# A change to a kernel

A Trainium2 kernel in raw Bass. Each change is traced through the code before it is run; then its result is given, and at the end why.

## The inputs

From the reference program:

~~~python
D_MODEL = 1024
BATCH = 1
SEQ = 1024
DEPTH = 2
DEC_BATCH = 8
DEC_SEQ = 4
PAST_LEN = 4096
PAGE_SIZE = 128
N_MIXERS = 2
N_ATTN_LAYERS = (DEPTH + 1) // 2
N_MLSTM_LAYERS = DEPTH // 2
N_META = 16
EPS = 1e-6
ATT_HEADS = 16
ATT_KV_HEADS = 4
ATT_GROUP = ATT_HEADS // ATT_KV_HEADS
ATT_HEAD_DIM = D_MODEL // ATT_HEADS
WINDOW = 128
ATT_BLOCK = 128
NUM_BUCKETS = 32
MAX_DISTANCE = 128
ML_HEADS = 4
ML_DK = (D_MODEL // 2) // ML_HEADS
ML_DV = D_MODEL // ML_HEADS
ML_CHUNK = 64
GATE_SOFTCAP = 15.0
D_FF = 4 * D_MODEL
kernel_name = "hybrid_swa_sink_mlstm_decoder_step"
~~~

The reference program's inputs, by name, type and shape:

~~~text
x_prompt: float32 [1, 1024, 1024]
x_sample: float32 [8, 4, 1024]
cache_k: float32 [1, 8, 128, 4, 64]
cache_v: float32 [1, 8, 128, 4, 64]
state_C: float32 [1, 8, 4, 128, 256]
state_n: float32 [1, 8, 4, 128]
state_m: float32 [1, 8, 4]
meta_tokens: float32 [16, 1024]
rel_table: float32 [32, 16]
norm_mix: float32 [2, 1024]
norm_mlp: float32 [2, 1024]
attn_w_qkv: float32 [1, 1024, 1536]
attn_q_norm: float32 [1, 64]
attn_k_norm: float32 [1, 64]
attn_sinks: float32 [1, 16]
attn_w_o: float32 [1, 1024, 1024]
mlstm_w_in: float32 [1, 1024, 3072]
mlstm_w_gate: float32 [1, 1024, 8]
mlstm_b_gate: float32 [1, 8]
mlstm_out_norm: float32 [1, 1024]
mlstm_w_out: float32 [1, 1024, 1024]
mlp_w_up: float32 [2, 1024, 4096]
mlp_w_down: float32 [2, 4096, 1024]
~~~

## The kernel

This version passes the check below. Parts that the changes do not touch are left out, as marked.

~~~python
from contextlib import ExitStack
import numpy as np
import concourse.bass as bass
from concourse import mybir
F32 = mybir.dt.float32
F32R = mybir.dt.float32r
ACT = mybir.ActivationFunctionType
ALU = mybir.AluOpType
AX = mybir.AxisListType.X
P = 128
D = 1024
KC = D // P
SEQ, META, NB, NS = 1024, 16, 8, 4
SAMPLE = NB * NS
BLK = 128
# ... lines 16 to 19 left out
TG = 358
TP = 3 * TG
# ... lines 22 to 57 left out
    for u0 in (U_MLP0, U_MLP1):
        if u0 <= u < u0 + 8 * SLICES:
            return (u - u0) % 8 >= 4
    return False
def shape_constants():
    c = {}
    c["ident"] = np.eye(P, dtype=np.float32)
    c["ones"] = np.ones((P, P), np.float32)
    two = np.zeros((P, P), np.float32)
    two[:HD, :HD] = 1.0
    two[HD:, HD:] = 1.0
    c["head_ones"] = two
    j, t = np.arange(P)[:, None], np.arange(P)[None, :]
    c["causal"] = np.where(j <= t, 0.0, NEG).astype(np.float32)
    js, ts = j[:SAMPLE], t[:, :SAMPLE]
    own = (js // NS == ts // NS) & (js <= ts)
    c["own_causal"] = np.zeros((P, SAMPLE), np.float32)
    c["own_causal"][:SAMPLE] = np.where(own, 0.0, NEG)
    c["pair"] = np.zeros((P, MH), np.float32)
    for h in range(MH):
        c["pair"][h, h] = c["pair"][32 + h, h] = 1.0
    return c
def bucket_constant():
    out = np.zeros((BUCKETS + 1, LINE), np.float32)
    exact = BUCKETS // 2
    for e in range(LINE):
        dist = 2 * BLK - 1 - e
        if 0 <= dist <= WIN:
            b = dist if dist < exact else exact + int(
                np.log(dist / exact) / np.log(MAX_DISTANCE / exact) * (BUCKETS - exact) + 1e-6)
            out[min(b, BUCKETS - 1), e] = 1.0
        else:
            out[BUCKETS, e] = NEG
    return out
def scan_constant():
    keep = np.ones((MH, TP), np.float32)
    keep[:, 0:SEQ:BLK] = 0.0
    keep[:, COL_S:COL_M:NS] = 0.0
    keep[:, COL_M] = 0.0
    return keep
CONST = shape_constants()
CONST_AT, _n = {}, 0
for _k, _v in CONST.items():
    CONST_AT[_k] = (_n, _n + _v.shape[1])
    _n += _v.shape[1]
CONST_COLS = _n
def build(nc, a, out, scratch):
    with ExitStack() as ctx:
        R0 = 16512
        R1 = R0 + 37024
        R2 = R1 + 34368
        R3 = R2 + 34368
        RAW = R3 + 34368
        WHI = RAW + 16384
        WLO = WHI + 16384
        R4 = WLO + 16384
        BUF = 4320
        RC = R4 + 4 * BUF
        def at(name, offset, shape, dt=F32):
            return nc.alloc_sbuf_tensor_at(name, shape, dt, offset=offset)
        x = at("x", R0, [P, KC, TP])
        x_tok = at("x_tok", R1, [P, TILES, D])
        h_hi = at("h_hi", R1, [P, KC, TP], F32R)
        h_lo = at("h_lo", R2, [P, KC, TP], F32R)
        act_hi = at("act_hi", R3, [P, 4, TP], F32R)
        act_lo = at("act_lo", R3 + 4 * TP * 4, [P, 4, TP], F32R)
        raw = at("raw", RAW, [P, 2, 2048])
# ... lines 125 to 130 stand in the diff
        relu_sq = at("relu_sq", R4 + 3 * BUF, [P, TP])
        head_rstd = at("head_rstd", R4 + 3 * BUF, [P, 3, TG])
        q = at("q", R3, [P, KC, TP])
        kn = at("kn", R0, [P, 2, TP])
        v_tok = at("v_tok", R0 + 8608, [P, TILES, KH * HD])
        bias = at("bias", R0 + 8608 + 9216, [P, QH, 2 * BLK])
        v_meta = at("v_meta", R0 + 8608 + 9216 + 16384, [META, KH * HD])
        vT = [at(f"vT{i}", R4 + i * BUF, [P, TP]) for i in range(2)]
        cst = at("cst", RC, [P, CONST_COLS])
        at_c = RC + (CONST_COLS * 4 + 31) // 32 * 32
        gains = at("gains", at_c, [P, 5, KC])
        qk_gain = at("qk_gain", at_c + 320, [P, 2])
        gain_rows = at("gain_rows", at_c + 352, [5 * KC, P])
        sinks = at("sinks", at_c + 160, [P, QH])
# ... lines 145 to 150 stand in the diff
        head_ones = cst[:, slice(*CONST_AT["head_ones"])]
        ps = ctx.enter_context(nc.psum_tensor("ps", [P, 8, 512], F32))
        def grp(ap):
            return ap.rearrange("p (g n) -> p g n", g=3)
        def grp1(ap):
            return ap[:, 0:COL_M].rearrange("p (g n) -> p g n", g=3)
        def rstd1(rows=slice(0, P)):
            return grp1(rstd[rows, :, :].rearrange("p g n -> p (g n)"))
        def sem(name):
            return ctx.enter_context(nc.semaphore(name))
        x_in = [sem(f"x_in{c}") for c in range(TILES)]
        ident_in, gains_in, const_in = sem("ident_in"), sem("gains_in"), sem("const_in")
        gains_t, gains_ready = sem("gains_t"), sem("gains_ready")
        xt_ready = sem("xt_ready")
        x_by_act, x_by_dve = sem("x_by_act"), sem("x_by_dve")
        raw_in = [sem("raw_in0"), sem("raw_in1")]
        w_hi_ready, w_lo_ready = sem("w_hi_ready"), sem("w_lo_ready")
        out_ready = sem("out_ready")
        out_free = sem("out_free")
        norm_sq, norm_acc, norm_summed = sem("norm_sq"), sem("norm_acc"), sem("norm_summed")
# ... lines 171 to 177 stand in the diff
        line_out = sem("line_out")
        cache_t, cache_c, stored = sem("cache_t"), sem("cache_c"), sem("stored")
        kv_out = sem("kv_out")
        raw_k8 = raw[:, :, :].rearrange("p s (k n) -> p s k n", k=8)
        raw_k4 = raw[:, :, :].rearrange("p s (k n) -> p s k n", k=4)
        raw_per = [16] * 2 + [64] * 4 + [64] * 4 + [16] * 200
        def raw_target(r):
            return sum(raw_per[r % 2:r + 1:2])
        def raw_unit(j, slot, down):
            if down:
                return raw_k4[:, slot, :, 256 * j:256 * j + 256]
            return raw_k8[:, slot, :, 128 * j:128 * j + 128]
        def unit_view(w, slot, down):
            return w[:, slot, :].rearrange("p (k n) -> p k n", k=4 if down else 8)
        def split_hi(act, slot, rslot, j, down, raw_wait, outs_wait):
            act.wait_ge(raw_in[rslot], raw_wait)
            if outs_wait is not None:
                act.wait_ge(out_ready, outs_wait)
            nc.scalar.activation(unit_view(w_hi, slot, down), raw_unit(j, rslot, down),
                                 ACT.Copy).then_inc(w_hi_ready, 1)
        def split_lo(dve, slot, rslot, j, down, hi_wait):
            dve.wait_ge(w_hi_ready, hi_wait)
            nc.vector.tensor_tensor(unit_view(w_lo, slot, down), raw_unit(j, rslot, down),
                                    unit_view(w_hi, slot, down).bitcast(F32), ALU.subtract
                                    ).then_inc(w_lo_ready, 1)
        def split_hi_static(act, u):
            if u < U_END:
                split_hi(act, u % 4, (u // 2) % 2, u % 2, is_down(u), raw_target(u // 2),
                         outs_through(u - 4) if u >= 4 else None)
        def split_lo_static(dve, u):
            if u < U_END:
                split_lo(dve, u % 4, (u // 2) % 2, u % 2, is_down(u), u + 1)
        def out_banks(n):
            return 3 * (n % 2)
        def chunk_mms(slot, k, kc, cols, bank, hi, lo, k_of, start, stop, w=TG):
            wh = w_hi[:, slot, :].rearrange("p (k n) -> p k n", k=kc)[:, k, cols]
            wl = w_lo[:, slot, :].rearrange("p (k n) -> p k n", k=kc)[:, k, cols]
            for g in range(3):
                o = ps[:, bank + g, 0:w]
                c = slice(g * w, g * w + w)
                nc.tensor.matmul(o, wh, hi[:, k_of, c], start=start, stop=False)
                nc.tensor.matmul(o, wh, lo[:, k_of, c], start=False, stop=False)
            for g in range(3):
                last = nc.tensor.matmul(ps[:, bank + g, 0:w], wl, hi[:, k_of, g * w:g * w + w],
                                        start=False, stop=stop)
            return last
        def w_block(w, slot, k, kc, cols):
            return w[:, slot, :].rearrange("p (k n) -> p k n", k=kc)[:, k, cols]
        def pass_hi(slot, k, kc, cols, bank, hi, start, width):
            for i, w in enumerate((w_hi, w_lo)):
                for g in range(3):
                    nc.tensor.matmul(ps[:, bank + g, 0:width], w_block(w, slot, k, kc, cols),
                                     hi[:, k, g * width:g * width + width], start=start and i == 0, stop=False)
        def pass_lo(slot, k, kc, cols, bank, lo, stop, width):
            for g in range(3):
                last = nc.tensor.matmul(ps[:, bank + g, 0:width], w_block(w_hi, slot, k, kc, cols),
                                        lo[:, k, g * width:g * width + width], start=False, stop=stop)
            return last
        def pe_unit(pe, u, n, hi, lo, sides=None, first_norm=None, side_at=(2, 4, 6), w=TG):
            pe.wait_ge(w_lo_ready, u + 1)
            if n >= 2:
                pe.wait_ge(out_free, n - 1)
            for k in range(KC):
                if first_norm is not None:
                    pe.wait_ge(norm_lo, KC * first_norm + k + 1)
                if sides and k in side_at:
                    sides(side_at.index(k))
                last = chunk_mms(u % 4, k, 8, slice(0, P), out_banks(n), hi, lo, k, k == 0, k == KC - 1, w)
            last.then_inc(out_ready, 1)
        def norm_cols(m):
            return slice(0, COL_M if m == 3 else TP)
        def norm_act(act, m, f, x, h_hi):
            t = norm_cols(m)
            nc.scalar.activation(h_hi[:, f, t], x[:, f, t], ACT.Copy,
# ... lines 252 to 254 left out
            nc.scalar.activation(sq[f % 2][:, t], x[:, f, t], ACT.Square).then_inc(norm_sq, 1)
        def norm_lo_dve(dve, m, f, x, h_hi, h_lo):
            dve.wait_ge(norm_hi, KC * m + f + 1)
            t = norm_cols(m)
            nc.vector.scalar_tensor_tensor(out=h_lo[:, f, t], in0=x[:, f, t], scalar=gains[:, gain_of[m], f:f + 1],
                                           in1=h_hi[:, f, t].bitcast(F32), op0=ALU.mult, op1=ALU.subtract
                                           ).then_inc(norm_lo, 1)
        def norm_acc_dve(dve, m, f):
# ... lines 263 to 265 left out
            first = sq[0] if f == 1 else acc
            t = norm_cols(m)
            nc.vector.tensor_tensor(acc[:, t], first[:, t], sq[f % 2][:, t], ALU.add).then_inc(norm_acc, 1)
        def norm_pe(pe, m, g):
# ... lines 270 to 272 left out
            w = TG1 if m == 3 else TG
            nc.tensor.matmul(ps[:, 6 + g % 2, 0:w], ones, acc[:, g * w:g * w + w], start=True, stop=True
                             ).then_inc(norm_summed, 1)
        def norm_rstd_act(act, m):
            r, w = (rstd1(), TG1) if m == 3 else (rstd[:, :, :], TG)
# ... lines 278 to 283 left out
        def times_rstd(dst, n, scale=1.0, rows=slice(0, P), w=TG):
            r = rstd[rows, :, :] if w == TG else rstd1(rows)
# ... lines 286 to 293 left out
                      (qk_gain[HD * half:HD * half + HD, 1:2], a["attn_k_norm"].rearrange("a d -> d a"))]
        for s in range(4):
            gp, ip = divmod(s, 2)
            small += [(sinks[:, 4 * s:4 * s + 4].rearrange("p (a b) -> p a b", a=2),
                       bass.AP(a["attn_sinks"].tensor, 8 * gp + 2 * ip, [[0, P], [4, 2], [1, 2]]))]
        def load_x(sp):
            for c in range(TILES):
                if c < NBLK:
                    sp.dma_start(x_tok[:, c, :], a["x_prompt"][0, c * P:c * P + P, :]).then_inc(x_in[c], 16)
                else:
                    sp.dma_start(x_tok[0:SAMPLE, c, :], a["x_sample"].rearrange("b s d -> (b s) d")
                                 ).then_inc(x_in[c], 16)
                    sp.dma_start(x_tok[SAMPLE:LAST, c, :], a["meta_tokens"]).then_inc(x_in[c], 16)
        def x_tile_wait(eng, c):
            eng.wait_ge(x_in[c], 16 if c < NBLK else 32)
        def load_pe(pe):
            pe.wait_ge(ident_in, 16)
            for c in range(TILES):
                x_tile_wait(pe, c)
                n = x_rows(c)
                for half in range(2):
                    i = 2 * c + half
                    if i >= 8:
                        pe.wait_ge((x_by_act, x_by_dve)[half], (i - 8) // 2 + 1)
                    for f in range(4):
                        last = nc.tensor.transpose(ps[:, i % 8, f * P:f * P + n],
                                                   x_tok[0:n, c, (4 * half + f) * P:(4 * half + f + 1) * P],
                                                   ident[0:n, 0:n])
                    last.then_inc(xt_ready, 1)
        def take_x(eng, c, half):
            n = x_rows(c)
            eng.wait_ge(xt_ready, 2 * c + half + 1)
            src = ps[:, (2 * c + half) % 8, :].rearrange("p (f n) -> p f n", f=4)[:, :, 0:n]
            return x[:, 4 * half:4 * half + 4, c * P:c * P + n], src
        def load_qkv(sp, r):
            w = a["attn_w_qkv"][0].rearrange("(k p) n -> p k n", p=P)
            if r >= 2:
                gp, i = (r - 2) // 2, 2 * (r % 2)
                dst = raw_k8[:, r % 2, :, :].rearrange("p k (c g d) -> p k c g d", c=2, g=2)
                for g in range(2):
                    for c in range(2):
                        c0 = gp * 512 + g * 256 + (i + c) * HD
                        sp.dma_start(dst[:, :, c, g, :], w[:, :, c0:c0 + HD]).then_inc(raw_in[r % 2], 16)
            else:
                c0 = 256 * (5 - r)
                sp.dma_start(raw_k8[:, r % 2, :, :], w[:, :, c0:c0 + 256]).then_inc(raw_in[r % 2], 16)
        def load_wo(sp, r):
            w = a["attn_w_o"][0].rearrange("(gp g i d) n -> gp g d i n", gp=2, g=2, i=4)
            c0 = 256 * (r - U_WO // 2)
            for gp in range(2):
                for g in range(2):
                    sp.dma_start(raw_k8[HD * g:HD * g + HD, r % 2, 4 * gp:4 * gp + 4, :],
                                 w[gp, g][:, :, c0:c0 + 256]).then_inc(raw_in[r % 2], 16)
        def load_cols(sp, w, r, c0):
            sp.dma_start(raw_k8[:, r % 2, :, :],
                         w.rearrange("(k p) n -> p k n", p=P)[:, :, c0:c0 + 256]).then_inc(raw_in[r % 2], 16)
        V_UNITS, K_UNITS = 2, 2
        def qk_dst(u):
            c = u - V_UNITS
            return kn[:, c, :] if c < K_UNITS else q[:, c - K_UNITS, :]
        def side_bank(s):
            return 6 + s % 2
        def qkv_side_pe(pe, u, g):
            s = 3 * u + g
            if s >= 2:
                t = s - 2
                pe.wait_ge(v_taken, t + 1) if t < 3 * V_UNITS else pe.wait_ge(qk_ln, t + 1 - 3 * V_UNITS)
# ... lines 361 to 369 stand in the diff
                for t in range(4 * g, min(4 * g + 4, TILES)):
                    n = x_rows(t)
                    last = nc.tensor.transpose(ps[0:n, side_bank(s), (t % 4) * P:(t % 4) * P + P],
                                               src[:, t * P:t * P + n], ident)
                last.then_inc(vt_ready, 1)
        def qkv_pe(pe):
            for u in range(12):
                if u == 0:
                    pe_unit(pe, u, u, h_hi, h_lo, first_norm=0)
                    for g in range(3):
# ... lines 380 to 386 stand in the diff
                act.wait_ge(qk_sum, s + 1)
                if u > V_UNITS:
                    act.wait_ge(qk_normed, s - 2)
                nc.scalar.activation(head_rstd[:, g, :], ps[:, side_bank(3 * u + g), 0:TG], ACT.Ln,
                                     scale=1.0 / HD, bias=eps[:, 0:1]).then_inc(qk_ln, 1)
                act.wait_ge(qk_ln, s + 1)
                nc.scalar.activation(head_rstd[:, g, :], head_rstd[:, g, :], ACT.Exp, scale=-0.5
                                     ).then_inc(qk_rstd, 1)
        def qkv_act(act):
            for u in range(12):
                split_hi_static(act, u + AHEAD)
                if u == 0:
# ... lines 399 to 411 stand in the diff
                if u >= V_UNITS:
                    gain = 1 if u < V_UNITS + K_UNITS else 0
                    dve.wait_ge(qk_rstd, 3 * (u - V_UNITS) + g + 1)
                    d = qk_dst(u)[:, g * TG:g * TG + TG]
                    nc.vector.scalar_tensor_tensor(out=d, in0=d, scalar=qk_gain[:, gain:gain + 1],
                                                   in1=head_rstd[:, g, :], op0=ALU.mult, op1=ALU.mult
                                                   ).then_inc(qk_normed, 1)
                else:
                    dve.wait_ge(vt_ready, 3 * u + g + 1)
                    if u == 0 and g == 0:
                        dve.wait_ge(x_saved, 16)
                        dve.wait_ge(norm_sq, KC)
                    n, tiles = (P, 4) if g < 2 else (LAST, 1)
                    nc.vector.tensor_copy(
                        v_tok[0:n, 4 * g:4 * g + tiles, u * P:(u + 1) * P],
                        ps[0:n, side_bank(3 * u + g), :].rearrange("p (t n) -> p t n", t=4)[:, 0:tiles, :]
                    ).then_inc(v_taken, 1)
        def qkv_dve(dve):
            for u in range(12):
                split_lo_static(dve, u + AHEAD)
                if u:
                    qkv_side_dve(dve, u - 1)
                dve.wait_ge(out_ready, u + 1)
# ... lines 435 to 440 stand in the diff
                for gp in range(2):
                    last = nc.tensor.transpose(ps[0:n, 6 + j, gp * P:gp * P + P], kn[:, gp, t * P:t * P + n], ident)
                last.then_inc(cache_t, 1)
        def caches_dve(dve):
            for j, (t, n) in enumerate(cache_src):
                dve.wait_ge(cache_t, j + 1)
                nc.vector.tensor_copy(tokout[j][0:n, :], ps[0:n, 6 + j, 0:256]).then_inc(cache_c, 1)
        def caches_v(sp):
            for i in range(2):
                src = a["cache_k" if i == 0 else "cache_v"][0]
                sp.dma_start(out[4 + i][0][:, 0:WIN - NS, :, :], src[:, NS:WIN, :, :]).then_inc(kv_out, 16)
            sp.wait_ge(v_taken, 6)
            sp.dma_start(out[3][0, 0].rearrange("s h d -> s (h d)"), v_tok[:, NBLK - 1, :]).then_inc(kv_out, 16)
            for b in range(NB):
                sp.dma_start(out[5][0, b, WIN - NS:WIN].rearrange("s h d -> s (h d)"),
                               v_tok[NS * b:NS * b + NS, NBLK, :]).then_inc(kv_out, 16)
        def caches_k(sp):
            sp.wait_ge(cache_c, 2)
            sp.dma_start(out[2][0, 0].rearrange("s h d -> s (h d)"), tokout[0][:, :]).then_inc(kv_out, 16)
            for b in range(NB):
                sp.dma_start(out[4][0, b, WIN - NS:WIN].rearrange("s h d -> s (h d)"),
                               tokout[1][NS * b:NS * b + NS, :]).then_inc(kv_out, 16)
        rel_ext = at("rel_ext", R4 + 2 * BUF, [BUCKETS + 1, QH])
        bucket = at("bucket", R4 + 2 * BUF + 64, [BUCKETS + 1, LINE])
        line = at("line", R0 + 35232, [QH, LINE])
        s_bias = at("s_bias", R1, [P, WIN + NS])
        line_in, line_mm, line_c = sem("line_in"), sem("line_mm"), sem("line_c")
        bias_in = sem("bias_in")
        rel_one = sem("rel_one")
        def bias_pool(pool):
            pool.dma_start(bucket[:, :], a["buckets"]).then_inc(line_in, 16)
            pool.dma_start(rel_ext[0:BUCKETS, :], a["rel_table"]).then_inc(line_in, 16)
        def line_src(base, dims):
            return bass.AP(scratch["line"].tensor, base, dims)
        def line_write(sp):
            sp.wait_ge(line_c, 1)
            sp.dma_start(scratch["line"][:, :, :], line[:, :].unsqueeze(1).to_broadcast([QH, BLK, LINE])
                         ).then_inc(line_out, 16)
        def bias_read(sp):
            sp.wait_ge(line_out, 16)
            sp.wait_ge(x_saved, 16)
            sp.wait_ge(norm_lo, KC)
            sp.wait_ge(norm_sq, KC)
            for s in range(4):
                gp, ip = divmod(s, 2)
                for par in range(2):
                    sp.dma_start(bias[:, 4 * s + 2 * par:4 * s + 2 * par + 2, :],
                                   line_src((8 * gp + 4 * par + 2 * ip) * BLK * LINE + BLK - 1,
                                            [[LINE - 1, P], [BLK * LINE, 2], [1, 2 * BLK]])
                                   ).then_inc(bias_in, 16)
# ... lines 491 to 498 stand in the diff
        o_hi = at("o_hi", R3, [P, KC, TP], F32R)
        o_lo = at("o_lo", R2, [P, KC, TP], F32R)
        s_done, s_taken, max_done = sem("s_done"), sem("s_taken"), sem("max_done")
        negm_done, logit_done, exp_done = sem("negm_done"), sem("logit_done"), sem("exp_done")
        den_done, rden_done, prob_ready = sem("den_done"), sem("rden_done"), sem("prob_ready")
# ... lines 504 to 510 stand in the diff
                return (COL_M, META), (0, None, 0), BLK, BLK + META, step
            col = BLK * (b - 1)
            if b == 1:
                return (col, BLK), (COL_M, None, META), BLK - META, 2 * BLK, step
            return (col, BLK), (col - BLK, b - 2, BLK), 0, 2 * BLK, step
        def att_scores_pe(pe, n):
            (qc, nq), (pc, _, npk), k0, k1, step = block_of(n)
            gp, ip = divmod(step, 2)
            if n >= 2:
                pe.wait_ge(s_taken, n - 1)
            for par in range(2):
                rows = slice(HD * par, HD * par + HD)
                bank = 2 * (n % 2) + par
                for i in range(2):
                    lhsT = q[rows, 4 * gp + 2 * ip + i, qc:qc + nq]
                    o = ps[0:nq, bank, 2 * BLK * i:2 * BLK * i + 2 * BLK]
                    if npk == BLK:
                        last = nc.tensor.matmul(o, lhsT, kn[rows, gp, pc:pc + 2 * BLK], start=True, stop=True)
                    else:
                        if npk:
                            nc.tensor.matmul(o[:, k0:BLK], lhsT, kn[rows, gp, pc:pc + npk],
                                             start=True, stop=True)
                        last = nc.tensor.matmul(o[:, BLK:k1], lhsT, kn[rows, gp, qc:qc + nq],
                                                start=True, stop=True)
            last.then_inc(s_done, 1)
        def att_transpose_pe(pe, n):
            (qc, nq), (pc, _, npk), k0, k1, step = block_of(n)
            pe.wait_ge(prob_ready, n + 1)
            if n >= 1:
                pe.wait_ge(pT_ready, n)
            for k in range(4):
                bank = 4 + k // 2
                for part, (c0, nk) in enumerate(((k0, npk), (BLK, nq))):
                    if nk:
                        o = ps[0:nk, bank, (k % 2) * 2 * BLK + part * BLK:][:, 0:nq]
                        last = nc.tensor.transpose(o, prob[p_buf(n)][0:nq, k, c0:c0 + nk],
                                                   ident[0:nq, 0:nq])
            last.then_inc(t_done, 1)
        def att_values_pe(pe, n):
            (qc, nq), (pc, pt, npk), k0, k1, step = block_of(n)
            b = n % TILES
            gp, ip = divmod(step, 2)
            pe.wait_ge(pT_ready, n + 1)
            if n >= 2:
                pe.wait_ge(o_taken, n - 1)
            for par in range(2):
                cols = slice((2 * gp + par) * HD, (2 * gp + par) * HD + HD)
                for i in range(2):
                    k = 2 * par + i
                    o = ps[HD * par:HD * par + HD, 6 + n % 2, BLK * i:BLK * i + nq]
                    if npk:
                        v = v_tok[:, pt, cols] if pt is not None else v_meta[:, cols]
                        nc.tensor.matmul(o, v, probT[0:npk, k, 0, 0:nq], start=True, stop=False)
                    v = v_tok[:, b - 1, cols] if b else v_meta[:, cols]
                    last = nc.tensor.matmul(o, v, probT[0:nq, k, 1, 0:nq], start=npk == 0, stop=True)
            last.then_inc(pv_done, 1)
        def att_pe(pe):
            pe.wait_ge(vmeta_done, 1)
            pe.wait_ge(v_taken, 6)
            for n in range(NG + LAG):
                if n == 2:
                    for g in range(3):
                        qkv_side_pe(pe, 11, g)
                if n == LAG:
                    pe.wait_ge(qk_ln, 30)
                if n >= LAG:
                    att_transpose_pe(pe, n - LAG)
                if n < NG:
                    att_scores_pe(pe, n)
                if n >= LAG:
                    att_values_pe(pe, n - LAG)
        def att_softmax_dve(dve, n):
            (qc, nq), (pc, _, npk), k0, k1, step = block_of(n)
            b3 = p_buf(n)
            st = stat[0:nq, b3, :, :]
# ... lines 586 to 593 stand in the diff
            pr = prob[b3][0:nq, :, k0:k1]
            nc.vector.scalar_tensor_tensor(out=pr, in0=src[:, :, k0:k1], scalar=HD ** -0.5,
                                           in1=bias[0:nq, 4 * step:4 * step + 4, k0:k1],
                                           op0=ALU.mult, op1=ALU.add).then_inc(s_taken, 1)
            dve.wait_ge(s_taken, n + 1)
            nc.vector.tensor_reduce(st[:, 0, :], pr, AX, ALU.max).then_inc(max_done, 1)
            dve.wait_ge(max_done, n + 1)
            nc.vector.scalar_tensor_tensor(out=st[:, 1, :], in0=st[:, 0, :], scalar=-1.0,
                                           in1=nsinks[0:nq, 4 * step:4 * step + 4],
                                           op0=ALU.mult, op1=ALU.min).then_inc(negm_done, 1)
            dve.wait_ge(negm_done, n + 1)
            nc.vector.tensor_tensor(st[:, 2, :], sinks[0:nq, 4 * step:4 * step + 4], st[:, 1, :], ALU.add
                                    ).then_inc(logit_done, 1)
        def att_exp_act(act, n):
            (qc, nq), (pc, _, npk), k0, k1, step = block_of(n)
            b3 = p_buf(n)
            st = stat[0:nq, b3, :, :]
            act.wait_ge(logit_done, n + 1)
            for k in range(4):
                pr = prob[b3][0:nq, k, k0:k1]
                nc.scalar.activation(pr, pr, ACT.Exp, bias=st[:, 1, k:k + 1], accum_out=st[:, 3, k:k + 1])
            nc.scalar.activation(esink[0:nq, b3, :], st[:, 2, :], ACT.Exp).then_inc(exp_done, 1)
        def att_den_dve(dve, n):
            nq = block_of(n)[0][1]
            b3 = p_buf(n)
            st = stat[0:nq, b3, :, :]
            dve.wait_ge(exp_done, n + 1)
            nc.vector.tensor_tensor(st[:, 3, :], st[:, 3, :], esink[0:nq, b3, :], ALU.add).then_inc(den_done, 1)
            dve.wait_ge(den_done, n + 1)
            nc.vector.reciprocal(st[:, 4, :], st[:, 3, :]).then_inc(rden_done, 1)
        def att_scale_pool(pool, n):
            (qc, nq), (pc, _, npk), k0, k1, step = block_of(n)
            b3 = p_buf(n)
            pool.wait_ge(rden_done, n + 1)
            pr = prob[b3][0:nq, :, k0:k1]
            nc.gpsimd.tensor_tensor(pr, pr, stat[0:nq, b3, 4, :].unsqueeze(2).to_broadcast([nq, 4, k1 - k0]),
                                    ALU.mult).then_inc(prob_ready, 1)
        def att_pT_act(act, n):
            (qc, nq), (pc, _, npk), k0, k1, step = block_of(n)
            act.wait_ge(t_done, n + 1)
            if n >= 1:
                act.wait_ge(pv_done, n)
            else:
                act.wait_ge(qk_normed, 30)
            src = ps[:, 4:6, :].rearrange("p b (i c s) -> p (b i) c s", i=2, c=2)
            if npk == BLK:
                nc.scalar.activation(probT[:, :, :, :], src, ACT.Copy).then_inc(pT_ready, 1)
            else:
                if npk:
                    nc.scalar.activation(probT[0:npk, :, 0, 0:nq], src[0:npk, :, 0, 0:nq], ACT.Copy)
                nc.scalar.activation(probT[0:nq, :, 1, 0:nq], src[0:nq, :, 1, 0:nq], ACT.Copy
                                     ).then_inc(pT_ready, 1)
        def o_views(n):
            (qc, nq), _, _, _, step = block_of(n)
            gp, ip = divmod(step, 2)
            c = 4 * gp + 2 * ip
            src = ps[:, 6 + n % 2, 0:2 * BLK].rearrange("p (i s) -> p i s", i=2)[:, :, 0:nq]
            return src, o_hi[:, c:c + 2, qc:qc + nq], o_lo[:, c:c + 2, qc:qc + nq]
        def att_o_act(act, n):
            src, hi, lo = o_views(n)
            act.wait_ge(pv_done, n + 1)
            nc.scalar.activation(hi, src, ACT.Copy).then_inc(o_hi_done, 1)
        def att_o_dve(dve, n):
            src, hi, lo = o_views(n)
            dve.wait_ge(o_hi_done, n + 1)
            nc.vector.tensor_tensor(lo, src, hi.bitcast(F32), ALU.subtract).then_inc(o_taken, 1)
        def att_act(act):
            for n in range(NG + LAG):
# ... lines 662 to 683 left out
        k_raw = at("k_raw", R1 + 544, [P, NB, KH * HD])
        kcT = at("kcT", R1 + 544 + 8192, [P, 2, NB, WIN])
        v_c = at("v_c", R1 + 544 + 16384, [P, NB, KH * HD])
        q_big = at("q_big", R1 + 544 + 24576, [P, 2, NB, 2 * P // NS])
        sb_new = at("sb_new", R4, [P, 4, SK])
        s_prob = at("s_prob", R4 + 2560, [P, 4, SK])
        pcT = at("pcT", R4 + 5120, [P, 4, P])
        pnT = at("pnT", R4 + 5120 + 2048, [SAMPLE, 4, P])
# ... lines 692 to 694 left out
        s_stat = at("s_stat", R4 + 5120 + 4096 + 32, [P, 6, 4])
# ... lines 696 to 724 left out
        def sample_dve2(dve):
# ... lines 726 to 774 left out
            for gp in range(2):
                src, hi, lo = sample_o(gp)
                inc(nc.vector.tensor_tensor(lo, src, hi.bitcast(F32), ALU.subtract))
# ... lines 778 to 783 left out
        def sample_act(act):
# ... lines 785 to 790 left out
            nc.scalar.activation(pcT[:, :, :], ps[:, 6, :].rearrange("p (t r) -> p t r", t=4), ACT.Copy
                                 ).then_inc(sa_steps, 1)
            act.wait_ge(sp_steps, 7)
            for gp in range(2):
                src, hi, lo = sample_o(gp)
                last = nc.scalar.activation(hi, src, ACT.Copy)
# ... lines 797 to 834 left out
        def add_x_dve(dve, n, f, x, m):
            dve.wait_ge(out_ready, n + 1)
            view, w = (grp1, TG1) if m == 3 else (grp, TG)
# ... lines 838 to 892 left out
        def mlp_cols(layer):
            return (slice(0, TP), TG, grp) if layer == 0 else (slice(0, COL_M), TG1, grp1)
        def mlp_slice_act(act, layer, u0, n0, i, prefetch=8, norm=None):
            ups = 4 * SLICES * layer
            t, _, _ = mlp_cols(layer)
            for j in range(8):
                if j < prefetch:
                    mlp_split_hi(act, u0, n0, i, j)
                if j < 4:
                    act.wait_ge(out_free, i * 12 + (n0 + j + 1))
                    nc.scalar.activation(act_hi[:, j, t], relu[j % 2][:, t], ACT.Square).then_inc(up_done, 1)
                elif norm:
# ... lines 905 to 909 left out
        def mlp_slice_dve(dve, layer, u0, n0, i, x, prefetch=8, norm=None):
# ... lines 911 to 913 left out
            for j in range(8):
                if j < prefetch:
                    mlp_split_lo(dve, u0, i, j)
                if j < 4:
# ... lines 918 to 930 left out
                    nc.vector.tensor_tensor(act_lo[:, j, t], relu_sq[:, t], act_hi[:, j, t].bitcast(F32),
                                            ALU.subtract).then_inc(act_split, 1)
# ... lines 933 to 970 left out
        t_i, t_f, b_row, jump, m_rel, m_abs, m_prev, keep = (
            at(nm, R0 + i * ROWB, [MH, TP]) for i, nm in enumerate(
# ... lines 973 to 977 left out
        wg_lo = at("wg_lo", at_c + 352, [P, KC, 64 + MH], F32R)
        rows_u = at("rows_u", R4, [P, TP])
        rows_m = at("rows_m", R4 + BUF, [P, TP])
        stage = at("stage", R4 + 3 * BUF, [P, TP])
        qk = at("qk", R3, [P, KC, TP])
        v = at("v", R0, [P, TILES, MH, VH])
        c0 = at("c0", R0, [P, NB, MH, VH])
        og = at("og", R1, [P, KC, TP])
        y_hi = at("y_hi", R3, [P, KC, TP], F32R)
        y_lo = at("y_lo", R1, [P, KC, TP], F32R)
        x2 = at("x2", R2, [P, KC, TP])
        h_hi2 = at("h_hi2", R0, [P, KC, TP], F32R)
        h_lo2 = at("h_lo2", R1, [P, KC, TP], F32R)
# ... lines 991 to 999 left out
        colv = at("colv", at_c + 352, [P, TILES, 2 * MH])
        mlast = at("mlast", at_c + 352 + 288, [P, MH])
        wk0 = at("wk0", at_c + 352 + 320, [P, MH])
        a_sb = at("a_sb", at_c + 352 + 352, [P, 2, MH])
        yst = at("yst", at_c + 352 + 384, [P, 5, MH])
# ... lines 1005 to 1042 left out
        def gates_pe(pe):
# ... lines 1044 to 1046 left out
            for k in range(KC):
# ... lines 1048 to 1050 left out
                for g in range(3):
                    o = ps[0:64 + MH, out_banks(n) + g, 0:TG]
                    c = slice(g * TG, g * TG + TG)
# ... lines 1054 to 1068 left out
        def gates_dve(dve):
# ... lines 1070 to 1073 left out
            nc.vector.tensor_tensor(grp(t_i[:, :]), ps[0:MH, out_banks(N_IN):out_banks(N_IN) + 3, 0:TG],
                                    rstd[0:MH, :, :], ALU.mult).then_inc(gate_dve, 1)
            nc.vector.tensor_tensor(grp(t_f[:, :]), ps[64:64 + MH, out_banks(N_IN):out_banks(N_IN) + 3, 0:TG],
                                    rstd[64:64 + MH, :, :], ALU.mult).then_inc(out_free, 1)
        def gates_dve2(dve):
# ... lines 1079 to 1093 left out
            do(nc.vector.tensor_tensor_scan(b_row[:, 0:T], keep[:, 0:T], t_f[:, 0:T], 0.0, ALU.mult, ALU.subtract))
            u = rows_u[0:MH, 0:T]
            do(nc.vector.scalar_tensor_tensor(out=u, in0=t_i[:, 0:T], scalar=CAP, in1=b_row[:, 0:T],
                                              op0=ALU.mult, op1=ALU.subtract))
# ... lines 1098 to 1114 left out
            do(nc.vector.tensor_tensor(m_prev[:, 0:T], m_prev[:, 0:T], m_rel[:, 0:T], ALU.subtract))
# ... lines 1116 to 1128 left out
        def rows_to_hbm(pool):
            pool.wait_ge(gate_act, 4)
            pool.dma_start(line_src(0, [[TP, MH], [1, T]]), rows_m[32:32 + MH, 0:T]).then_inc(rows_out, 16)
            pool.dma_start(line_src(MH * TP, [[TP, MH], [1, T]]), rows_m[64:64 + MH, 0:T]).then_inc(rows_out, 16)
        def mlast_load(sp):
            sp.wait_ge(rows_out, 32)
            sp.wait_ge(out_ready, N_IN + 1)
            sp.dma_start(mlast[SAMPLE:LAST, :].unsqueeze(2), line_src(T - 1, [[0, META], [TP, MH], [1, 1]]),
                         allow_slow_non_contiguous=True).then_inc(mlast_in, 16)
        def bc_load(sp, c):
# ... lines 1139 to 1141 left out
            sp.dma_start(bc[:, (c + 1) % 2, :, :], line_src(BLK * (c - 1), [[0, P], [TP, 2 * MH], [1, BLK]])
# ... lines 1143 to 1164 left out
        def in_side_pe(pe, vc, g):
# ... lines 1166 to 1171 left out
            for t in range(4 * g, min(4 * g + 4, TILES)):
                n = x_rows(t)
                last = nc.tensor.transpose(ps[0:n, side_bank(s), (t % 4) * P:(t % 4) * P + P],
                                           stage[:, t * P:t * P + n], ident)
            last.then_inc(vt2_ready, 1)
        def in_pe(pe):
            for c in range(24):
# ... lines 1179 to 1183 left out
                pe_unit(pe, U_IN + c, N_IN + 1 + c, h_hi, h_lo, sides, w=TG if c < 16 else TG1)
        def in_side_dve(dve, vc):
# ... lines 1186 to 1191 left out
            for g in range(3):
                dve.wait_ge(vt2_ready, 3 * vc + g + 1)
                n, tiles = (P, 4) if g < 2 else (LAST, 1)
                nc.vector.tensor_copy(
                    v[0:n, 4 * g:4 * g + tiles, vc // 2, P * (vc % 2):P * (vc % 2) + P],
                    ps[0:n, side_bank(3 * vc + g), :].rearrange("p (t n) -> p t n", t=4)[:, 0:tiles, :]
# ... lines 1198 to 1212 left out
        def in_dve(dve):
            for c in range(24):
# ... lines 1215 to 1225 left out
                elif c < 16:
# ... lines 1227 to 1282 left out
        def first_keys_pe(pe, g):
            if g == 0:
                keys_pe(pe, 0)
            elif g == 1:
# ... lines 1287 to 1402 left out
        def y_lo_dve(dve, c):
            cs = slice(BLK * (c - 1), BLK * c)
            dve.wait_ge(yhi_ready, c)
            nc.vector.tensor_tensor(y_lo[:, :, cs], y_g[:, :, :], y_hi[:, :, cs].bitcast(F32), ALU.subtract
# ... lines 1407 to 1437 left out
        def squares_act(act, c):
# ... lines 1439 to 1441 left out
            for h in range(MH):
                act.wait_ge(num_ready, 4 * (c - 1) + h + 1)
                nc.scalar.activation(y_tok[:, h, :], ps[:, h, 0:DV], ACT.Square, scale=DV ** -0.5,
                                     accum_out=yst[:, 2, h:h + 1])
            nc.scalar.activation(yst[:, 0, :], ps[:, 0:MH, DV], ACT.Square).then_inc(sq_ready, 1)
# ... lines 1447 to 1451 left out
        def y_tok_act(act, c):
            act.wait_ge(r_ready, c)
            for h in range(MH):
                last = nc.scalar.activation(y_tok[:, h, :], ps[:, h, 0:DV], ACT.Copy, scale=yst[:, 4, h:h + 1])
            last.then_inc(ytok_ready, 1)
        def y_hi_act(act, c):
            act.wait_ge(y_ready, c)
            nc.scalar.activation(y_hi[:, :, BLK * (c - 1):BLK * c], y_g[:, :, :], ACT.Copy).then_inc(yhi_ready, 1)
# ... lines 1460 to 1533 left out
        s_den = at("s_den", at_c + 352 + 480, [SAMPLE, 4, MH])
# ... lines 1535 to 1567 left out
        def s_dve(dve):
# ... lines 1569 to 1573 left out
            for b in range(NB + 1):
# ... lines 1575 to 1599 left out
                if b == 6:
                    dve.wait_ge(sm_act, 5)
                    inc(nc.vector.tensor_tensor(y_lo[:, :, SC], y_f[:, :, :], y_hi[:, :, SC].bitcast(F32),
                                                ALU.subtract))
# ... lines 1604 to 1620 left out
        def s_act(act):
# ... lines 1622 to 1624 left out
            for h in range(MH):
                last = nc.scalar.activation(y_sq[:, h, :], y_s[:, h, :], ACT.Square, scale=DV ** -0.5,
# ... lines 1627 to 1633 left out
            nc.scalar.activation(y_hi[:, :, SC], y_f[:, :, :], ACT.Copy).then_inc(sm_act, 1)
# ... lines 1635 to 1732 left out
        def _(act):
            act.preload_act_table_set("natural_log_exp_and_others")
            act.dma_start(cst[:, :], a["const"]).then_inc(ident_in, 16)
# ... lines 1736 to 1740 left out
            for c in range(TILES):
                o, i = take_x(act, c, 0)
                nc.scalar.activation(o, i, ACT.Copy).then_inc(x_by_act, 1)
# ... lines 1744 to 1756 left out
            for dst, src in wg_cols:
                last = nc.scalar.activation(wg_hi[:, :, dst], wg_raw[:, :, src], ACT.Copy)
# ... lines 1759 to 1773 left out
            for i in range(0, 2 * TILES, 2):
                o, src = y_take(act, i)
                nc.scalar.activation(o, src, ACT.Copy).then_inc(y_act, 1)
        @block.vector
        def _(dve):
            nc.vector.memset(eps[:, :], EPS)
            nc.vector.memset(x[:, :, T:TP], 0.0)
# ... lines 1781 to 1802 left out
            nc.vector.memset(o_hi[:, :, T:TP].bitcast(F32), 0.0)
            nc.vector.memset(o_lo[:, :, T:TP].bitcast(F32), 0.0)
# ... lines 1805 to 1809 left out
            for dst, src in wg_cols:
                last = nc.vector.tensor_tensor(wg_lo[:, :, dst], wg_raw[:, :, src], wg_hi[:, :, dst].bitcast(F32),
                                               ALU.subtract)
# ... lines 1813 to 1867 left out
_SCRATCH = {"x0": [P, KC, TP], "x1": [P, KC, TP], "og": [P, KC, TP], "line": [QH, BLK, LINE]}
# ... lines 1869 to 1888 left out
~~~

## The check

Each version is built for the chip and then run in the instruction-level simulator with its race detector on. The run must end, and the outputs must be finite and agree with the reference within bounds. A version can fail by a data race, a semaphore race, a deadlock, NaN or inf, wrong values, a read of memory that it has not written, or a refusal by the build. The simulator fills memory that was never written with NaN and refuses most reads of bytes that still belong to an earlier tile.

## Change 1, to the kernel above

~~~diff
--- before.py
+++ after.py
@@ -125,6 +125,9 @@
         w_hi = at("w_hi", WHI, [P, 4, 1024], F32R)
         w_lo = at("w_lo", WLO, [P, 4, 1024], F32R)
         sq = [at(f"sq{i}", R4 + i * BUF, [P, TP]) for i in range(2)]
+        hsq_hi = at("hsq_hi", R4, [P, TP], F32R)
+        hsq_f = at("hsq_f", R4 + BUF, [P, TP])
+        hsq_lo = at("hsq_lo", R4 + BUF, [P, TP], F32R)
         relu = [at(f"relu{i}", R4 + i * BUF, [P, TP]) for i in range(2)]
         rstd = at("rstd", R4 + 2 * BUF, [P, 3, TG])
         acc = at("acc", R4 + 3 * BUF, [P, TP])
@@ -145,6 +148,7 @@
         nsinks = at("nsinks", at_c + 224, [P, QH])
         eps = at("eps", at_c + 288, [P, 1])
         tokout = [at(f"tokout{i}", at_c + 352 + i * 1024, [P, 256]) for i in range(2)]
+        head_ones_r = at("head_ones_r", at_c + 352 + 1024, [P, P], F32R)
         gain_of = (0, 2, 1, 3)
         ident = cst[:, slice(*CONST_AT["ident"])]
         ones = cst[:, slice(*CONST_AT["ones"])]
@@ -171,7 +175,7 @@
         norm_ln, norm_rstd = sem("norm_ln"), sem("norm_rstd")
         norm_hi, norm_lo = sem("norm_hi"), sem("norm_lo")
         x_saved, x1_saved, x_back = sem("x_saved"), sem("x1_saved"), sem("x_back")
-        head_sq = sem("head_sq")
+        head_sq, head_lo = sem("head_sq"), sem("head_lo")
         qk_sum, qk_ln, qk_rstd, qk_normed = sem("qk_sum"), sem("qk_ln"), sem("qk_rstd"), sem("qk_normed")
         vt_ready, v_taken = sem("vt_ready"), sem("v_taken")
         up_done, act_split, sq_done = sem("up_done"), sem("act_split"), sem("sq_done")
@@ -361,9 +365,11 @@
             elif s == 0:
                 pe.wait_ge(norm_ln, 3)
             if u >= V_UNITS:
-                pe.wait_ge(head_sq, u - V_UNITS + 1)
-                nc.tensor.matmul(ps[:, side_bank(s), 0:TG], head_ones, sq[u % 2][:, g * TG:g * TG + TG],
-                                 start=True, stop=True).then_inc(qk_sum, 1)
+                pe.wait_ge(head_lo, u - V_UNITS + 1)
+                o = ps[:, side_bank(s), 0:TG]
+                nc.tensor.matmul(o, head_ones_r[:, :], hsq_hi[:, g * TG:g * TG + TG], start=True, stop=False)
+                nc.tensor.matmul(o, head_ones_r[:, :], hsq_lo[:, g * TG:g * TG + TG], start=False, stop=True
+                                 ).then_inc(qk_sum, 1)
             else:
                 pe.wait_ge(out_free, u + 1)
                 src = vT[u]
@@ -380,7 +386,7 @@
                         norm_pe(pe, 0, g)
                 else:
                     pe_unit(pe, u, u, h_hi, h_lo, lambda g, u=u: qkv_side_pe(pe, u - 1, g),
-                            side_at=(2, 4, 6) if u > 1 else (5, 6, 7))
+                            side_at=(2, 4, 6) if u == 2 else (5, 6, 7) if u == 1 else (4, 5, 6))
         def qkv_side_act(act, u):
             for g in range(3):
                 s = 3 * (u - V_UNITS) + g
@@ -399,13 +405,16 @@
                     norm_rstd_act(act, 0)
                 elif u > V_UNITS:
                     qkv_side_act(act, u - 1)
+                if u == V_UNITS:
+                    act.wait_ge(ident_in, 16)
+                    nc.scalar.activation(head_ones_r[:, :], head_ones, ACT.Copy)
+                    act.wait_ge(vt_ready, 3 * V_UNITS)
                 if u >= V_UNITS:
                     act.wait_ge(out_free, u + 1)
-                    if u < 2 * V_UNITS:
-                        act.wait_ge(vt_ready, 3 * (u - V_UNITS) + 3)
-                    else:
-                        act.wait_ge(qk_sum, 3 * (u - V_UNITS - 1))
-                    nc.scalar.activation(sq[u % 2][:, :], qk_dst(u), ACT.Square).then_inc(head_sq, 1)
+                    if u > V_UNITS:
+                        act.wait_ge(qk_sum, 3 * (u - V_UNITS))
+                    nc.scalar.activation(hsq_f[:, :], qk_dst(u), ACT.Square)
+                    nc.scalar.activation(hsq_hi[:, :], qk_dst(u), ACT.Square).then_inc(head_sq, 1)
             qkv_side_act(act, 11)
         def qkv_side_dve(dve, u):
             for g in range(3):
@@ -435,6 +444,10 @@
                 if u == 0:
                     dve.wait_ge(norm_rstd, 1)
                 times_rstd(grp(qk_dst(u) if u >= V_UNITS else vT[u][:, :]), u)
+                if u >= V_UNITS:
+                    dve.wait_ge(head_sq, u - V_UNITS + 1)
+                    nc.vector.tensor_tensor(hsq_lo[:, :], hsq_f[:, :], hsq_hi[:, :].bitcast(F32), ALU.subtract
+                                            ).then_inc(head_lo, 1)
         cache_src = [(NBLK - 1, BLK), (NBLK, SAMPLE)]
         def caches_pe(pe):
             for j, (t, n) in enumerate(cache_src):
@@ -491,8 +504,8 @@
         NG = 4 * TILES
         P_BUFS = 4
         LAG = 3
-        prob = [at(f"prob{i}", R4 + i * 4096 if i < 3 else R1 + 29216, [P, 4, 2 * BLK]) for i in range(P_BUFS)]
-        probT = at("probT", R4 + 3 * 4096, [P, 4, 2, BLK])
+        prob = [at(f"prob{i}", (R4, R4 + 4096, R4 + 2 * BUF, R1 + 29216)[i], [P, 4, 2 * BLK]) for i in range(P_BUFS)]
+        probT = at("probT", R4 + 2 * BUF + 4096, [P, 4, 2, BLK])
         at_s = at_c + 352 + 2048
         stat = at("stat", at_s, [P, P_BUFS, 5, 4])
         esink = at("esink", at_s + 320, [P, P_BUFS, 4])
@@ -504,7 +517,7 @@
         t_done, pT_ready, pv_done = sem("t_done"), sem("pT_ready"), sem("pv_done")
         o_hi_done, o_taken, vmeta_done = sem("o_hi_done"), sem("o_taken"), sem("vmeta_done")
         def p_buf(n):
-            return (n + P_BUFS - 1) % P_BUFS
+            return (3, 2, 0, 1)[n % P_BUFS]
         def block_of(n):
             step, b = divmod(n, TILES)
             if b == 0:
@@ -586,8 +599,6 @@
             dve.wait_ge(s_done, n + 1)
             if n >= P_BUFS:
                 dve.wait_ge(t_done, n - P_BUFS + 1)
-            elif n == 1:
-                dve.wait_ge(qk_sum, 27)
             elif n == 2:
                 dve.wait_ge(qk_sum, 30)
             src = ps[0:nq, 2 * (n % 2):2 * (n % 2) + 2, :].rearrange("p b (i s) -> p (b i) s", i=2)
~~~

### Trace

1. The hunks, in order.
 - New names `hsq_hi` (R4, 4296 bytes), and `hsq_f` and `hsq_lo` (both R4+4320).
 - New `head_ones_r`, 512 bytes at `at_c+1376`.
 - New semaphore `head_lo`.
 - `qkv_side_pe`: one F32 matmul on `sq` becomes two F32R matmuls on `hsq_hi` and `hsq_lo`, into banks 6/7.
 - `side_at`: u=2 keeps (2,4,6), u=1 keeps (5,6,7), u>2 takes (4,5,6).
 - `qkv_act`: the constant copy, a `vt_ready` wait, and two squares.
 - `qkv_dve`: a subtraction with a `head_sq` wait and a `head_lo` increment.
 - `prob` and `probT` move, `p_buf` is permuted, and the n=1 `qk_sum` wait goes.

2. Is `head_ones_r` written before it is read, and from loaded data? ACT waits `ident_in` 16, and the DMA behind it is `act.dma_start(cst[:, :], a["const"])`, the whole constant tile, `head_ones` included. The copy carries no increment. The later `hsq_hi` activation on the same engine increments `head_sq`, and the Trainium skill (PSUM page) calls the ScalarE queue strict FIFO, with updates attached to an instruction firing at its completion. PE waits `head_lo` 1, which DVE posts after `head_sq` 1. The read is behind the write.

3. Who else owns `at_c+1376..1888`? `gain_rows` occupies `at_c+352..864`, so it is clear. `tokout[1]` occupies `at_c+1376..2400` and overlaps fully. Its writer is `caches_dve`, after `cache_t`. The last reader of `head_ones_r` is `qkv_side_pe(pe, 11, g)` inside `att_pe` at n=2. Where `caches_pe` is called is in left-out lines. Its banks 6 and 7 are also those of side 11, whose printed waits name only `qk_ln` and `head_lo`, not `cache_c`. That fits a call after attention but does not prove it. This stays a small open risk.

4. May ACT overwrite `vT[0]` and `vT[1]` at u=2? The transposes of units 0 and 1 post `vt_ready` 1 to 6, and ACT waits `vt_ready, 3 * V_UNITS` = 6. PE does side 1 within unit 2 at k=2,4,6, so `out_ready` 3, and hence `out_free` 3, come after those transposes anyway. The wait can always be met: s=3..5 need `v_taken` 2..4, and 4 comes from DVE at u=2 after `vt_ready` 4. Both overwrites are ordered.

5. First trip, u=2. DVE runs `times_rstd` into `kn[:,0]`, giving `out_free` 3. ACT then writes `hsq_f` and `hsq_hi`; `head_sq`=1. DVE waits `head_sq` 1 and writes `hsq_lo` over `hsq_f`, the same bytes element for element. VectorE warns of trouble only for a partial overlap from a shifted start, and there is no shift here. `head_lo`=1. PE at u=3, k=4, waits `head_lo` 1 and issues both matmuls.

6. Trip u=3: can DVE's new wait close a cycle? ACT at u=3 runs `qkv_side_act(2)`, needing `qk_sum` 1..3; PE posts those in unit 3 from `head_lo` 1. DVE at u=3 runs `qkv_side_dve(2)` on `qk_rstd` 1..3, then `out_ready` 4, `times_rstd`, `out_free` 4. ACT waits `out_free` 4 and `qk_sum` 3, then posts `head_sq` 2; DVE continues. Each wait points to an earlier action. PE's s=8 waits `qk_ln` 1, from ACT in the same trip, before ACT needs unit 3's output. Weight splits for the next units are issued at the top of the trip with `u + AHEAD`. The value of AHEAD is left out, but its lines and the s=8 wait are unchanged.

7. A middle trip, u=7, and the last, u=11. At u=7 ACT waits `qk_sum` 15, which counts units 2 to 6, so PE has finished both old operands before they are overwritten; DVE's read of `hsq_hi` preceded its `head_lo`. The wait in side 6, g=2 (s-2 = 12), needs `qk_normed` of unit 5, done by DVE at u=6. At u=11 `head_sq` and `head_lo` reach 10. Side 11 asks `head_lo` 10, after scores 0 and 1, which need no `s_taken`. No cycle.

8. Does the tighter `side_at` hurt the PSUM banks? Each side step starts with `start=True` into bank 6 or 7 and accumulates immediately with `start=False`. The main unit's matmuls between steps use banks 0 to 5, so the flag clear over a whole bank, as the PSUM page describes, touches no open group. Reuse of a bank waits for `v_taken` of s-2 up to s=7 and for `qk_ln` of s-2 from s=8 on. Closer spacing can only stall PE.

9. Are the new operands legal and right? Both matmul operands are F32R, [128,128] by [128,358]; 358 fp32 fit one bank. `hsq_hi` comes from an ACT write into F32R and `hsq_lo` from a DVE subtraction into F32R, as `w_hi` and `w_lo` do. The slices cover 3×358=1074 columns. The ones are exact in any rounding and hi plus lo restores the square, so the values hold.

10. The attention buffers: `prob0` R4..+4096, `prob1` +4096..8192, `prob2` +8640..12736, `probT` +12736..16832, below 17280. `p_buf` gives 3,2,0,1. At n=1 DVE writes `prob2` without the removed `qk_sum` 27: is something still alive there? `hsq_*` end at +8616. `rstd` (+8640..12936) had its last reader in DVE's own `times_rstd(11)`; DVE later passed `head_sq` 10, behind `out_free` 12. `head_rstd` begins at +12960. Nothing live remains.

11. At n=2 `prob0` covers `hsq_hi`, and DVE waits `qk_sum` 30, the end of all head sums. At n=3 `prob1` covers both hsq buffers, later on the same DVE stream. `probT` covers `head_rstd` and the tail of `rstd`; ACT waits `qk_normed` 30 at n=0. From n=4 on `t_done` n-3 guards reuse, since the permutation has period 4.

12. The tail: blocks 34 and 35 now sit in `prob0` and `prob1`, where `sb_new` and `s_prob` later lie. Those writers' waits are left out. PE's last transposes precede `pv_done` 36, which `att_o_dve(35)` needs through `o_hi_done`, so DVE writers after that are covered.

13. Weighing: no certain fault appears on the printed lines. The riskiest new access is the single `hsq` pair, rewritten every unit; `act.wait_ge(qk_sum, 3 * (u - V_UNITS))` closes it, together with `head_sq` and `head_lo`. The residue is the unseen call of `caches_pe` and the unseen waits of the sample buffers' writers. The forecast is a pass.

Verdict before the run: it passes the check (chance of passing: 80 in 100).

### Result

The version passed the check. It also gave the right result on a Trainium2 chip.

## Why change 1 passed

A near version failed with a data race:

~~~text
RaceCondition: Single-core race (core 0)
WRITE(prob0_90) without proper synchronization with prior op READ(hsq_hi_60) which is PE instruction #1026, but this WRITE is only synchronized with PE instructions through #1025.
Prior Instruction I-5334 :  PE Matmult wait:S[head_lo]>=10 out=[dt.float32@ps_set+3584:[[4096, 128], [1, 358]]] in=[dt.float32r@hsq_hi_60_set:[[1074, 128], [1, 358]], dt.float32r@head_ones_r_85_set:[[128, 128], [1, 128]]] start_tensor_calc=True stop_tensor_calc=False tile_size=(128, 128) tile_position=(0, 0) 
[cut]
~~~

From that version to this one:

~~~diff
--- before.py
+++ after.py
@@ -505,6 +505,6 @@
         P_BUFS = 4
         LAG = 3
-        prob = [at(f"prob{i}", R4 + i * 4096 if i < 3 else R1 + 29216, [P, 4, 2 * BLK]) for i in range(P_BUFS)]
-        probT = at("probT", R4 + 3 * 4096, [P, 4, 2, BLK])
+        prob = [at(f"prob{i}", (R4, R4 + 4096, R4 + 2 * BUF, R1 + 29216)[i], [P, 4, 2 * BLK]) for i in range(P_BUFS)]
+        probT = at("probT", R4 + 2 * BUF + 4096, [P, 4, 2, BLK])
         at_s = at_c + 352 + 2048
         stat = at("stat", at_s, [P, P_BUFS, 5, 4])
@@ -518,5 +518,5 @@
         o_hi_done, o_taken, vmeta_done = sem("o_hi_done"), sem("o_taken"), sem("vmeta_done")
         def p_buf(n):
-            return (n + P_BUFS - 1) % P_BUFS
+            return (3, 2, 0, 1)[n % P_BUFS]
         def block_of(n):
             step, b = divmod(n, TILES)
@@ -600,6 +600,4 @@
             if n >= P_BUFS:
                 dve.wait_ge(t_done, n - P_BUFS + 1)
-            elif n == 1:
-                dve.wait_ge(qk_sum, 27)
             elif n == 2:
                 dve.wait_ge(qk_sum, 30)
~~~

The easiest place to break is the first use of the old square buffers by `prob`. `hsq_hi` and `hsq_lo` are a single pair, and the last unit's head sums run late: `qkv_side_pe(pe, 11, g)` sits in `att_pe` at n=2, after scores 0 and 1, and raises `qk_sum` to 28, 29 and 30.

The near version kept `(n + P_BUFS - 1) % P_BUFS`, so n=1 wrote `prob0` at R4 behind `qk_sum` 27 only. The message names that pair: WRITE(prob0_90) against READ(hsq_hi_60) by a PE Matmult that waits `head_lo` 10. Its output offset 3584 is 7×512, bank 7, which side 11 uses for g=0 and g=2; that it is #1026, right after the synchronized #1025, points to g=0. The 27 sufficed for the old `sq[u % 2]`: unit 11 used `sq[1]` from R4+4320, while `prob0` ended at R4+4096.

Here `(3, 2, 0, 1)[n % P_BUFS]` sends n=1 to `prob2` at R4+8640. The hsq buffers end at R4+8616, so the dropped 27 protects nothing. n=2 takes `prob0` after `dve.wait_ge(qk_sum, 30)`, and n=3 takes `prob1` later on the same engine.

The rule comes from the message and the code: a buffer that one engine reads may be rewritten by another engine only when the write is synchronized with the last read.

The trace in hindsight. The forecast was right. Steps 10 and 11 decided it: they place `prob2` at +8640..12736, clear of the hsq buffers, and put the first write of `prob0` behind `qk_sum` 30, which is the hazard the near version's message shows.

Step 3's list of owners is incomplete: `wg_lo`, from `at_c+352` with at least 2048 bytes, also covers `head_ones_r`, and the waits in front of its write are left out. Steps 3 and 12 rested on left-out lines: where `caches_pe` is called, and the waits of the writers of `sb_new` and `s_prob`. Step 6 left AHEAD unseen, and step 10 takes the reads of `rstd` from a partly left-out `times_rstd`. The pass settles the overlap of `tokout[1]` with `head_ones_r` and the tail buffers as far as the race detector reaches; the correct chip result is a separate run.

To carry over. When a change replaces alternating buffers by one pair that every unit rewrites, recheck each later tile laid over those bytes: the wait before its first write must count the last unit's reads (here `qk_sum` 30, not 27), or that write must land elsewhere.
